# Two-level recursion for the m4 product extended to the opening pair of each column chunk, with its right-hand sums formed earlier

A Trainium2 kernel in Tile, reviewed for correctness before it was run.

## The reference

~~~python
import numpy as np
def setup_inputs():
    m, k, n = 4096, 4096, 4096
    return {
        "a": np.random.randn(m, k).astype(np.float32),
        "b": np.random.randn(k, n).astype(np.float32),
        "bias": np.random.randn(n).astype(np.float32),
    }
def reference(a: np.ndarray, b: np.ndarray, bias: np.ndarray) -> np.ndarray:
    return np.tanh(np.matmul(a, b) + bias)
import numpy as _np_drawn
_drawn = setup_inputs
def setup_inputs():
    _np_drawn.random.seed(43460892)
    return _drawn()
~~~

## The kernel before

This version passed the check below.

~~~python
from contextlib import ExitStack
import concourse.bass as bass
import concourse.tile as tile
from concourse import mybir
from concourse._compat import with_exitstack
from concourse.bass import ds
P = 128
QP = 32
NB = 512
NCW = 2 * NB
T = 16
TB = 4
TP = T // 2
PLAIN = 3
WARM = 8
fp32 = mybir.dt.float32
fp16 = mybir.dt.float16
bf16 = mybir.dt.bfloat16
ADD = mybir.AluOpType.add
SUB = mybir.AluOpType.subtract
MUL = mybir.AluOpType.mult
TANH = mybir.ActivationFunctionType.Tanh
COPY = mybir.ActivationFunctionType.Copy
PRODUCTS = {
    0: ("m2", "s2", "b11"),
    2: ("m5", "s5", "b22"),
    4: ("m3", "a11", "d3"),
    5: ("m1", "s1", "d1"),
    6: ("m4", "a22", "d4"),
    8: ("m6", "s6", "e6"),
    10: ("m7", "s7", "e7"),
}
SLOTS = 7
LEAD = 3
FIRST = {0: 6, 2: 0, 4: 4, 5: 5, 6: 2, 8: 8, 10: 10}
LAST = (ds(0, 384), ds(384, 128))
TWICE = {1: ("m3", "m4"), 2: ("m3", "m4"), 3: ("m3", "m4")}
TWO = {"m3": ("a11", "d3", "c", 0), "m4": ("a22", "d4", "d", 1)}
PLACE = {
    "m3": {"s2": 0, "s5": 1, "s1": 2, "s6": 3, "s7": 0},
    "m4": {"s2": 1, "s5": 2, "s1": 0, "s6": 3, "s7": 1},
}
OVER = {"e6": (0, 1), "e7": (1, 0)}
HALF = (ds(0, NB // 2), ds(NB // 2, NB // 2))
QUADS = ("a11", "a12", "a21", "a22")
ORDER = "ABCCBAABCCBAABCCBAABCCBA"
ROWS = {"A": (0, 1), "B": (2, 3), "C": (4, 5)}
CTILES = (("e7_2", "e6_2"), ("e7_3", "e6_3"))
@with_exitstack
def kernel_body(
    ctx: ExitStack,
    tc: tile.TileContext,
    a: bass.AP,
    b: bass.AP,
    bias: bass.AP,
    out: bass.AP,
):
    nc = tc.nc
    M, K = a.shape
    K2, N = b.shape
    assert (M, K, K2, N) == (4096, 4096, 4096, 4096)
    NC = N // NCW
    NP = M // (2 * P)
    KQ = K // 4
    singles = ctx.enter_context(tc.tile_pool(name="singles", bufs=1))
    bops = ctx.enter_context(tc.tile_pool(name="bops", bufs=1))
    quads = ctx.enter_context(tc.tile_pool(name="quads", bufs=2))
    sums = ctx.enter_context(tc.tile_pool(name="sums", bufs=3))
    wide = ctx.enter_context(tc.tile_pool(name="wide", bufs=8))
    temps = ctx.enter_context(tc.tile_pool(name="temps", bufs=2))
    outs = ctx.enter_context(tc.tile_pool(name="outs", bufs=3))
    psum = ctx.enter_context(tc.tile_pool(name="psum", bufs=1, space=bass.MemoryType.PSUM))
    dram = ctx.enter_context(tc.tile_pool(name="dram", bufs=1, space=bass.MemoryType.DRAM))
    ctx.enter_context(tc.manual_schedule())
    def tt(out_, in0, in1, op):
        nc.vector.tensor_tensor(out=out_, in0=in0, in1=in1, op=op)
    zeros = singles.tile([P, NB], fp16, name="zeros")
    ident = singles.tile([P, P], fp16, name="ident")
    scratch = [dram.tile([P, 4, T, P], fp16, name=f"scratch_{i}") for i in range(NP)]
    def bank(n, s, what):
        two = items[n][2] is not None
        if what == "w":
            return banks[5 + 2 * (n % 2)]
        if what == "z":
            return banks[4 + 2 * (n % 2) + (s if two else 0)]
        return banks[(0 if what == "d" else 2) + (s if two else n % 2)]
    items = []
    for c in range(NC):
        order = list(range(NP)) if c % 2 == 0 else list(range(NP - 1, -1, -1))
        duo = tuple(order[:2])
        if c > 0:
            items += [(c, duo, 0, True), (c, duo, 1, True)]
        items += [(c, (i,), None, False) for i in order[2 if c else PLAIN:-2]]
        duo = tuple(reversed(order[-2:]))
        if c < NC - 1:
            items += [(c, duo, 0, False), (c, duo, 1, False)]
        else:
            items += [(c, (i,), None, False) for i in order[-2:]]
    early = {*range(5, NP)}
    partner, twos = {}, {}
    for c in TWICE:
        alone = [
            n for n, item in enumerate(items)
            if item[0] == c and item[2] is None and (c > 1 or item[1][0] in early)
        ]
        alone = alone[: len(alone) // 2 * 2]
        partner.update(zip(alone[::2], alone[1::2]))
        twos.update({n: [i for i in TWICE[c] if i == "m3" or n > alone[1]] for n in alone})
    second = {v: k for k, v in partner.items()}
    def by_two(n, what):
        return what in twos.get(n, ())
    def again(n):
        return items[n][3]
    def stays(n):
        return n + 2 < len(items) and items[n + 2][3]
    def natural(n):
        c, pairs, part, _ = items[n]
        return not again(n) and (c == 0 or (c == 1 and pairs[0] not in early))
    def kept(n):
        c, pairs, part, _ = items[n]
        return natural(n) and (c == 1 or pairs[0] in early)
    nat, aset = {}, {}
    def load_nat(n, r):
        c, pairs, part, _ = items[n]
        for u in range(2):
            if n < LEAD:
                tl = wide.tile([P, 4, KQ // 2], fp16, name="nat", tag="wide")
                for q in (0, 2, 1, 3):
                    src = a[ds((2 * pairs[0] + r) * P, P), ds(q * KQ + u * KQ // 2, KQ // 2)]
                    nc.gpsimd.dma_start(
                        out=tl[ds(q * QP, QP), :, :],
                        in_=src.rearrange("(mb p) k -> p mb k", p=QP),
                    )
            elif part is None:
                tl = wide.tile([P, 2, KQ], fp16, name="nat", tag="wide")
                for q in (0, 2, 1, 3):
                    src = a[ds((2 * pairs[0] + r) * P + u * 2 * QP, 2 * QP), ds(q * KQ, KQ)]
                    nc.gpsimd.dma_start(
                        out=tl[ds(q * QP, QP), :, :],
                        in_=src.rearrange("(mb p) k -> p mb k", p=QP),
                    )
            else:
                tl = wide.tile([P, 4, KQ // 2], fp16, name="nat", tag="wide")
                for q in (0, 2, 1, 3):
                    src = a[ds((2 * pairs[u] + r) * P, P), ds(q * KQ + part * KQ // 2, KQ // 2)]
                    nc.gpsimd.dma_start(
                        out=tl[ds(q * QP, QP), :, :],
                        in_=src.rearrange("(mb p) k -> p mb k", p=QP),
                    )
            nat[n, r, u] = tl
    def quad(n, name):
        if name not in aset[n]:
            aset[n][name] = quads.tile([P, T, P], fp16, name=name, tag=name)
        return aset[n][name]
    def transpose(dst, src, lowest):
        nb, tb = src.shape[2], src.shape[3] // QP
        split = [(0, nb, "P mb b (t x) -> P mb b t x")]
        if lowest:
            split = [(0, 1, "P mb b (x t) -> P mb b t x"), (1, nb - 1, split[0][2])]
        for b0, n, order in split:
            if n:
                nc.vector.transpose(
                    dst[:, ds(b0 * tb, n * tb), :].rearrange(
                        "P (b t) (mb p) -> P mb b t p", t=tb, p=QP
                    ),
                    src[:, :, ds(b0, n), :].rearrange(order, t=tb),
                )
    def turn(n, name, u):
        c, pairs, part, _ = items[n]
        r, h = int(name[1]) - 1, int(name[2]) - 1
        src = nat[n, r, u].rearrange("P mb (b h k) -> P mb b h k", h=2, k=TB * QP)[:, :, :, h, :]
        if part is None and n >= LEAD:
            dst = quad(n, name)[:, :, ds(u * 2 * QP, 2 * QP)]
        else:
            dst = quad(n, name)[:, ds(u * TP, TP), :]
        transpose(dst, src, h == 0 and not part and not (u and n < LEAD))
    def stored(n, name):
        c, pairs, part, _ = items[n]
        i = QUADS.index(name)
        if part is None:
            return [(quad(n, name), scratch[pairs[0]][:, i, :, :])]
        return [
            (quad(n, name)[:, ds(s * TP, TP), :], scratch[p][:, i, ds(part * TP, TP), :])
            for s, p in enumerate(pairs)
        ]
    def keep(n, name):
        if kept(n):
            for here, there in stored(n, name):
                nc.sync.dma_start(out=there, in_=here)
    def fetch(n, name):
        for here, there in stored(n, name):
            nc.sync.dma_start(out=here, in_=there)
    def asum(n, name, half=None):
        s = aset[n]
        x, y = {
            "s2": ("a21", "a22"), "s5": ("a12", "a11"), "s1": ("a22", "a11"),
            "s6": ("a21", "a11"), "s7": ("a22", "a12"),
        }[name]
        over = {"s6": "a21", "s7": "a12"}.get(name)
        if half == 1:
            pass
        elif over is None or stays(n):
            s[name] = sums.tile([P, T, P], fp16, name=name, tag="sum")
        else:
            s[name] = s[over]
        ts_ = ds(0, T) if half is None else ds(half * TP, TP)
        tt(s[name][:, ts_], s[x][:, ts_], s[y][:, ts_], SUB)
    bop, raw = {}, {}
    side = bops.tile([P, TB, NCW], fp16, name="side", tag="side")
    def new_bop(name, blk):
        if blk == 0 and name in ("b11", "e6"):
            bop[name, blk] = side[:, :, ds(0 if name == "b11" else NB, NB)]
        else:
            bop[name, blk] = bops.tile([P, TB, NB], fp16, name=f"{name}_{blk}", tag=f"{name}_{blk}")
        return bop[name, blk]
    def load_b(dst, c, blk, h, j, nt=TB):
        off = b.offset + (2 * blk + h) * TB * QP * N + c * NCW + j * NB
        dx, dt = (1, QP) if h or blk else (TB, 1)
        for t in range(0, TB, nt):
            for q in (0, 2, 1, 3):
                src = bass.AP(
                    tensor=b.tensor, offset=off + (q * KQ + t * dt) * N,
                    ap=[[dx * N, QP], [dt * N, nt], [1, NB]],
                )
                nc.gpsimd.dma_start(out=dst[ds(q * QP, QP), ds(t, nt)], in_=src)
    def load_raw(name, c, blk):
        raw[name, blk] = wide.tile([P, TB, NB], fp16, name=name, tag="wide")
        nt = TB // 2 if c == 2 and name == "b21" else TB
        load_b(raw[name, blk], c, blk, *((0, 1) if name == "b12" else (1, 0)), nt)
    def load_op(name, c, blk):
        load_b(new_bop(name, blk), c, blk, *((0, 0) if name == "b11" else (1, 1)))
    def bsum(name, blk):
        x, y, op = {
            "d3": ("b12", "b22", ADD), "d1": ("b11", "b22", SUB), "d4": ("b11", "b21", ADD),
            "e6": ("b11", "b12", ADD), "e7": ("b21", "b22", ADD),
        }[name]
        x, y = (bop[i, blk] if (i, blk) in bop else raw[i, blk] for i in (x, y))
        tt(new_bop(name, blk), x, y, op)
    bias_bc = singles.tile([P, NCW], fp32, name="bias_bc")
    def load_bias(c):
        nb = NB if c == NC - 1 else NCW
        for n0 in range(0, NCW, nb):
            src = bias[ds(c * NCW + n0, nb)]
            nc.sync.dma_start(
                out=bias_bc[:, ds(n0, nb)],
                in_=bass.AP(tensor=src.tensor, offset=src.offset, ap=[[0, P], *src.ap]),
            )
    def bias_parts():
        x = bops.tile([2 * QP, 2, NB], fp32, name="x", tag="d1_1")
        parts = bops.tile([2 * QP, 3, NB], bf16, name="parts", tag="d4_1")
        pick = bops.tile([2 * QP, 2, P], bf16, name="pick", tag="e6_1")
        nc.vector.memset(zeros, 0.0)
        nc.vector.memset(ident, 1.0)
        nc.vector.memset(x[:, 0], 0.0)
        nc.sync.dma_start(out=x[::QP, 0], in_=bias[:NCW].rearrange("(j n) -> j n", n=NB))
        nc.vector.memset(pick, 0.0)
        for j in range(2):
            nc.vector.memset(pick[ds(j * QP, 1), j], 1.0)
        return x, parts, pick
    def split_bias(i, x, parts, pick):
        if i == 0:
            nc.vector.tensor_scalar(
                out=parts[:, 0], in0=x[:, 0], scalar1=3e38, scalar2=-3e38,
                op0=mybir.AluOpType.min, op1=mybir.AluOpType.max,
            )
            tt(x[:, 1], x[:, 0], parts[:, 0], SUB)
        else:
            nc.vector.tensor_copy(parts[:, 1], x[:, 1])
            tt(parts[:, 2], x[:, 1], parts[:, 1], SUB)
    def spread_bias(x, parts, pick):
        ps = [psum.tile([P, NB], fp32, name="spread", tag=f"ps_{4 + j}") for j in range(2)]
        for i in range(3):
            for j in range(2):
                nc.tensor.matmul(ps[j], pick[:, j], parts[:, i], start=i == 0, stop=i == 2)
        for j in range(2):
            nc.scalar.copy(bias_bc[:, ds(j * NB, NB)], ps[j])
    state, asides = {}, {}
    def last_product(n, left, right):
        c, (pair,), part, _ = items[n]
        st = state[n, 0]
        for to, half, queue in ((st["v"], LAST[0], nc.sync), (st["w"], LAST[1], nc.scalar)):
            for t in range(T):
                nc.tensor.matmul(
                    to[:, half], aset[n][left][:, t, :], bop[right, t // TB][:, t % TB, half],
                    start=False, stop=t == T - 1, skip_group_check=True,
                )
            o = new_out()
            nc.scalar.activation(o[:, half], to[:, half], TANH)
            queue.dma_start(
                out=out[ds((2 * pair + 1) * P, P), ds(c * NCW + NB + half.start, half.size)],
                in_=o[:, half],
            )
    def product(n, what, left, right):
        c, pairs, part, _ = items[n]
        for s, pair in enumerate(pairs):
            st = state.setdefault((n, s), {})
            where = {"m2": "z", "m5": "z", "m1": "z", "m7": "z", "m3": "c", "m4": "d", "m6": "v"}[what]
            if n < LEAD:
                where = {"m1": "w", "m7": "w"}.get(what, where)
            st[where] = bank(n, s, where)
            ts_ = range(T) if part is None else range(TP)
            for i, t in enumerate(ts_):
                at = aset[n][left][:, t + s * TP, :]
                tb = t if part is None else part * TP + t
                bt = bop[right, tb // TB][:, tb % TB, :]
                nc.tensor.matmul(
                    st[where], at, bt,
                    start=(what == "m2" or n < LEAD and what == "m1") and i == 0, stop=i == len(ts_) - 1,
                    skip_group_check=True,
                )
            if n < LEAD:
                lead_after(n, what, st)
            else:
                after(n, s, what, st)
    def store(o, pair, r, c, j):
        nc.sync.dma_start(
            out=out[ds((2 * pair + r) * P, P), ds(c * NCW + j * NB, NB)], in_=o
        )
    def new_out():
        return outs.tile([P, NB], fp32, name="o", tag="o")
    def result(src, *where):
        o = new_out()
        nc.scalar.activation(o, src, TANH)
        store(o, *where)
    def after(n, s, what, st):
        c, pairs, part, _ = items[n]
        pair = pairs[s]
        first, last = part in (None, 0), part in (None, 1)
        if what == "m2":
            add21 = bias_bc[:, :NB] if first else asides[pair][0]
            add12 = bias_bc[:, NB:] if first else asides[pair][1]
            st["d"] = bank(n, s, "d")
            if by_two(n, "m4"):
                st["ds"] = temps.tile([P, NB], fp32, name="ds", tag="ds")
                tt(st["ds"], st["z"], add21, ADD)
            else:
                tt(st["d"], st["z"], add21, ADD)
            st["s"] = temps.tile([P, NB], fp32, name="s", tag="sc")
            tt(st["s"], st["z"], add12, SUB)
        elif what == "m5":
            st["c"] = bank(n, s, "c")
            if by_two(n, "m3"):
                tt(st["s"], st["z"], st["s"], SUB)
                if n in second:
                    twice_after(n, "m3")
            else:
                tt(st["c"], st["z"], st["s"], SUB)
        elif what == "m3":
            if last:
                st["cs"] = temps.tile([P, NB], fp32, name="cs", tag="sc")
                nc.scalar.copy(st["cs"], st["c"])
                if not first:
                    tt(st["cs"], st["cs"], asides[pair][2], ADD)
                result(st["c"], pair, 0, c, 1)
            else:
                asides[pair] = [
                    tl[:, i]
                    for tl in (wide.tile([P, 2, NB], fp32, name="aside", tag="wide") for _ in range(2))
                    for i in range(2)
                ]
                nc.scalar.copy(asides[pair][1], st["c"])
        elif what == "m1":
            if last:
                st["v"] = bank(n, s, "v")
                if n in partner:
                    twice(n, "m3", 2)
                if n < len(items) - 1:
                    tt(st["v"], st["cs"], st["z"], SUB)
                else:
                    st["w"] = bank(n - 1, s, "z")
                    for to, half in ((st["v"], LAST[0]), (st["w"], LAST[1])):
                        tt(to[:, half], st["cs"][:, half], st["z"][:, half], SUB)
            else:
                st["v"] = bank(n, s, "v")
                nc.scalar.activation(st["v"], st["z"], COPY, scale=-1.0)
        elif what == "m4":
            if last:
                st["ds"] = temps.tile([P, NB], fp32, name="ds", tag="ds")
                nc.scalar.copy(st["ds"], st["d"])
                if not first:
                    tt(st["ds"], st["ds"], asides[pair][3], ADD)
                result(st["d"], pair, 1, c, 0)
            else:
                nc.scalar.copy(asides[pair][0], st["d"])
        elif what == "m6":
            if last:
                result(st["v"], pair, 1, c, 1)
            else:
                nc.scalar.copy(asides[pair][2], st["v"])
        else:
            if last:
                if n in twos and n + 2 < len(items) and not again(n + 2) and not natural(n + 2):
                    fetch(n + 2, "a12")
                o = new_out()
                tt(o, st["ds"], st["z"], SUB)
                nc.scalar.activation(o, o, TANH)
                store(o, pair, 0, c, 0)
            else:
                nc.scalar.activation(asides[pair][3], st["z"], COPY, scale=-1.0)
    lefts, rights, away = [], {}, {}
    def new_right(what, *names):
        for name in names:
            rights[what, name] = wide.tile([P, TP, NB // 2], fp16, name="g", tag="wide")
    def new_lefts():
        lefts[:] = [
            tl[:, ds(i * TP, TP)]
            for tl in (wide.tile([P, T, P], fp16, name="h", tag="wide") for _ in range(2))
            for i in range(2)
        ]
    def quarter(what, r, j, i):
        return bop[TWO[what][1], 2 * r + i][:, :, HALF[j]]
    def twice_right(what, name):
        x, y, op = {
            "d1": ((0, 0), (1, 1), SUB), "d4": ((0, 0), (1, 0), ADD), "d3": ((0, 1), (1, 1), ADD),
            "e6": ((0, 0), (0, 1), ADD), "e7": ((1, 0), (1, 1), ADD),
        }[name]
        over = OVER.get(name)
        for i in range(2):
            if (what, name) in rights:
                to = rights[what, name][:, ds(i * TB, TB)]
            else:
                to = quarter(what, *over, i)
            tt(to, quarter(what, *x, i), quarter(what, *y, i), op)
    def move(what, c, out_):
        for name, (r, j) in OVER.items():
            if out_:
                away[what, c, name] = dram.tile([P, TP, NB // 2], fp16, name=f"away_{what}_{c}_{name}")
            for i in range(2):
                there = away[what, c, name][:, ds(i * TB, TB)]
                here = quarter(what, r, j, i)
                nc.sync.dma_start(*(there, here) if out_ else (here, there))
    def twice_left(n, what, name):
        left = TWO[what][0]
        p, q = ([aset[i][left][:, ds(h * TP, TP)] for h in range(2)] for i in (n, partner[n]))
        x, y = {
            "s2": (q[0], q[1]), "s5": (p[1], p[0]), "s1": (q[1], p[0]),
            "s6": (q[0], p[0]), "s7": (p[1], q[1]),
        }[name]
        tt(lefts[PLACE[what][name]], x, y, SUB)
    def twice_clear(n, what):
        where = TWO[what][2]
        for i, j in ((n, 1), (partner[n], 0)):
            nc.scalar.copy(bank(i, 0, where)[:, HALF[j]], zeros[:, HALF[0]])
    def twice(n, what, group):
        left_, right_, where, wh = TWO[what]
        p, q = bank(n, 0, where), bank(partner[n], 0, where)
        w = banks[5 + 2 * (n % 2)][:, HALF[wh]]
        def one(to, left, right):
            over = OVER.get(right, right)
            for t in range(TP):
                if isinstance(left, str):
                    at = lefts[PLACE[what][left]][:, t]
                else:
                    at = aset[left[0]][left_][:, left[1] * TP + t]
                if (what, right) in rights:
                    bt = rights[what, right][:, t]
                else:
                    bt = quarter(what, *over, t // TB)[:, t % TB]
                nc.tensor.matmul(
                    to, at, bt, start=False, stop=t == TP - 1, skip_group_check=True
                )
        if group == 0:
            one(q[:, HALF[0]], "s2", (0, 0))
            one(p[:, HALF[1]], "s5", (1, 1))
            x = new_out()[:, HALF[0]]
            nc.scalar.copy(x, q[:, HALF[0]])
            tt(w, x, p[:, HALF[1]], ADD)
        elif group == 1:
            one(w, "s1", "d1")
            one(q[:, HALF[0]], (partner[n], 1), "d4")
            one(p[:, HALF[1]], (n, 0), "d3")
            x = new_out()[:, HALF[0]]
            nc.scalar.copy(x, w)
            tt(p[:, HALF[0]], q[:, HALF[0]], x, SUB)
            tt(q[:, HALF[1]], p[:, HALF[1]], x, SUB)
        if group in (2, 3):
            one(p[:, HALF[0]], "s7", "e7")
        if group in (2, 4):
            one(q[:, HALF[1]], "s6", "e6")
        if group in (2, 3):
            twice_after(n, what)
        if group in (2, 4) and what == "m4":
            twice_after(partner[n], what)
    def twice_after(n, what):
        c, (pair,), part, _ = items[n]
        st = state[n, 0]
        if what == "m3":
            st["cs"] = temps.tile([P, NB], fp32, name="cs", tag="sc")
            tt(st["cs"], st["c"], st["s"], ADD)
            result(st["cs"], pair, 0, c, 1)
        else:
            tt(st["ds"], st["ds"], st["d"], ADD)
            result(st["ds"], pair, 1, c, 0)
    def lead_bias(n):
        nc.scalar.copy(bank(n, 0, "d"), bias_bc[:, :NB])
    def set_aside(st):
        st["zs"] = temps.tile([P, NB], fp32, name="zs", tag="sc")
        nc.scalar.copy(st["zs"], st["z"])
    def lead_add(n):
        c, (pair,), part, _ = items[n]
        st = state[n, 0]
        if n == 0:
            set_aside(st)
        tt(st["d"], st["d"], st["zs"], ADD)
        st["ds"] = temps.tile([P, NB], fp32, name="ds", tag="ds")
        nc.scalar.copy(st["ds"], st["d"])
    def lead_after(n, what, st):
        c, (pair,), part, _ = items[n]
        if what == "m2":
            st["c"] = bank(n, 0, "c")
            tt(st["c"], bias_bc[:, NB:], st["z"], SUB)
            if n:
                set_aside(st)
        elif what == "m3":
            st["cs"] = temps.tile([P, NB], fp32, name="cs", tag="sc")
            nc.scalar.copy(st["cs"], st["c"])
            result(st["d"], pair, 1, c, 0)
        elif what == "m1":
            st["v"] = st["c"]
            tt(st["v"], st["cs"], st["w"], SUB)
        elif what == "m5":
            o = new_out()
            tt(o, st["cs"], st["z"], ADD)
            nc.scalar.activation(o, o, TANH)
            store(o, pair, 0, c, 1)
            tt(st["ds"], st["ds"], st["z"], SUB)
        elif what == "m6":
            result(st["v"], pair, 1, c, 1)
        elif what == "m7":
            o = new_out()
            tt(o, st["ds"], st["w"], SUB)
            nc.scalar.activation(o, o, TANH)
            store(o, pair, 0, c, 0)
    work = {}
    def at_slot(slot, f, *args):
        work.setdefault(slot, []).append((f, args))
    def prepare(n):
        s0 = SLOTS * (n - 1)
        part = items[n][2]
        if again(n):
            at_slot(s0, lambda: aset[n].update((i, aset[n - 2][i]) for i in QUADS))
        elif natural(n):
            loads = {0: (-5, -4), 1: (4, 5), 2: (6, 7)}.get(n, (s0 - 7, s0 - 4))
            for r in (1, 0):
                at_slot(loads[1 - r], load_nat, n, r)
                if n == 1 and r:
                    at_slot(loads[0], store_ends, "A")
            turns = {
                0: (("a22", (-2, -1)), ("a21", (-2, -1)), ("a11", (3, 3)), ("a12", (3, 4))),
                1: (("a22", (5, 6)), ("a21", (5, 6)), ("a11", (8, 9)), ("a12", (8, 9))),
                2: (("a22", (10, 10)), ("a21", (12, 12)), ("a11", (14, 14)), ("a12", (15, 15))),
                3: (("a22", (15, 15)), ("a21", (17, 17)), ("a11", (18, 18)), ("a12", (19, 19))),
            }.get(n, [(i, (s0 + x, s0 + y)) for i, (x, y) in {
                "a22": (0, 0), "a21": (2, 2), "a11": (3, 4), "a12": (5, 5)
            }.items()])
            for name, at in turns:
                at_slot(at[0], turn, n, name, 0)
            for name, at in turns:
                at_slot(at[1], turn, n, name, 1)
                if n == 0 and name == "a22":
                    at_slot(-1, asum, n, "s2", 0)
                if n:
                    at_slot(at[1], keep, n, name)
        else:
            behind = n - 2 in partner
            for name, at in (
                ("a22", 1 if behind and by_two(n - 2, "m4") else 0), ("a21", 1),
                ("a11", -1 if n in second else 0 if behind else 2), ("a12", 4),
            ):
                if name != "a12" or n - 2 not in twos:
                    at_slot(s0 + at, fetch, n, name)
        late = stays(n)
        end_ = n == len(items) - 1
        sums_at = {"s2": 4, "s5": 6, "s1": 9}
        sums_at["s6"] = 12 if late else 13 if end_ else 8
        sums_at["s7"] = 15 if late else 12 if end_ else 13
        if n == 0:
            at_slot(-1, asum, n, "s2", 1)
            sums_at = {"s1": 10, "s5": 11, "s6": 12, "s7": 13}
        elif n == 1:
            sums_at = {"s2": 6, "s1": 9, "s5": 9, "s6": 13, "s7": 15}
        elif n == 2:
            sums_at = {"s2": 6, "s1": 8, "s5": 9, "s6": 12, "s7": 13}
        elif n == 3:
            sums_at["s2"] = 3
        elif n - 2 in partner and by_two(n - 2, "m4"):
            sums_at["s2"] = 3
        if n - 2 in twos and n not in twos and part is None:
            sums_at["s5"] = 8
        for name, at in sums_at.items():
            at_slot(s0 + at, asum, n, name)
        if n < LEAD:
            at_slot(s0 + 11, lead_add, n)
            if n:
                at_slot(s0 + 4, lead_bias, n)
    def change(c, part, n):
        s0 = SLOTS * n
        blks = (2 * part, 2 * part + 1)
        for i, blk in enumerate(blks):
            at_slot(s0 + 1, load_op, "b11", c, blk)
            at_slot(s0 + 3, load_op, "b22", c, blk)
            at_slot(s0 + (4 if part else -3), load_raw, "b12", c, blk)
            at_slot(s0 + (8 if part else -2), load_raw, "b21", c, blk)
            s1 = s0 + 2 * part + i
            at_slot(s1 + 8, bsum, "d3", blk)
            at_slot(s1 + 9, bsum, "e6", blk)
            at_slot(s1 + 11, bsum, "d1", blk)
            at_slot(s1 + 12, bsum, "d4", blk)
            at_slot(s1 + 13, bsum, "e7", blk)
    mb = {}
    def opening_b(i, *js):
        for j in js or (0, 1):
            name = f"b{i % 2 + 1}{j + 1}"
            if i % 2 == j:
                load_op(name, 0, i // 2)
            else:
                load_raw(name, 0, i // 2)
    def right(kt, j):
        i, t = divmod(kt, TB)
        name = f"b{i % 2 + 1}{j + 1}"
        return (bop if i % 2 == j else raw)[name, i // 2][:, t, :]
    def down(m, j, k0, k1, fresh=False, stop=False):
        for kt in range(k0, k1):
            nc.tensor.matmul(
                mb[m % 4, j], aq[m, kt // T][:, kt % T, :], right(kt, j),
                start=fresh and kt == k0, stop=stop and kt == k1 - 1, skip_group_check=True,
            )
    aq = {}
    for h in range(2):
        for m in range(4):
            aq[m, h] = quads.tile([P, T, P], fp16, name=f"o{QUADS[m]}", tag=QUADS[m])
        for m in ROWS["C"]:
            aq[m, h] = bops.tile([P, T, P], fp16, name="ao", tag=CTILES[h][m - 4])
    rest = [(temps, "sc"), (temps, "ds"), (outs, "o"), (temps, "sc"), (temps, "ds"), (outs, "o"), (outs, "o")]
    taken = [0]
    def narrow(name):
        pool, tag = rest[taken[0] % len(rest)]
        taken[0] += 1
        return pool.tile([P, NB], fp32, name=name, tag=tag)
    spill = {}
    def put_aside(m, j):
        spill[m, j] = narrow("spill")
        nc.scalar.copy(spill[m, j], mb[m % 4, j])
    def bring_back(m, j):
        nc.scalar.copy(mb[m % 4, j], spill.pop((m, j)))
    def add_bias(m, aside):
        for j in range(2):
            to = spill[m, j] if aside else mb[m, j]
            tt(to, to, bias_bc[:, ds(j * NB, NB)], ADD)
    landed = {}
    def land(key, m, k0, nk, nrow=2):
        tl = sums.tile([P, 4 * nrow, nk * QP], fp16, name="land", tag="sum")
        for q in (0, 2, 1, 3):
            src = a[ds(m * P, nrow * P), ds(q * KQ + k0 * QP, nk * QP)]
            nc.gpsimd.dma_start(
                out=tl[ds(q * QP, QP)], in_=src.rearrange("(mb p) k -> p mb k", p=QP)
            )
        landed[key] = (tl, m, k0, nk)
    def turn_in(key, rows, k0=None, nk=None):
        tl, m0, l0, ln = landed[key]
        k0, nk = (l0, ln) if k0 is None else (k0, nk)
        for m in rows:
            src = tl[:, ds(4 * (m - m0), 4), ds((k0 - l0) * QP, nk * QP)]
            transpose(
                aq[m, k0 // T][:, ds(k0 % T, nk), :],
                src.rearrange("P mb (b k) -> P mb b k", k=min(nk, TB) * QP), k0 == 0,
            )
    def fill(n, w):
        ps = psum.tile([P, NB], fp32, name="warm", tag="ps_3")
        for i in range(n):
            nc.tensor.matmul(
                ps[:, ds(0, w)], zeros[:, :P], zeros[:, :w], start=i == 0, stop=i == n - 1
            )
    first = sums.tile([P, 4, 4, TB * QP], fp16, name="first", tag="sum")
    coarse = [bops.tile([P, 4, TB * QP], fp32, name="coarse", tag=t) for t in ("d3_1", "d3_2")]
    def load_first(m, queue, out_):
        src = a[ds(m * P, P), :].rearrange("p (q k) -> p q k", q=4)[:, :, ds(0, TB * QP)]
        queue.dma_start(out=out_, in_=src)
    load_first(0, nc.sync, coarse[0])
    load_first(1, nc.scalar, coarse[1])
    bias_tiles = bias_parts()
    fill(WARM, NB)
    load_first(2, nc.gpsimd, first[:, 2])
    nc.gpsimd.affine_select(
        out=ident, in_=ident, compare_op=mybir.AluOpType.is_equal, fill=0.0,
        base=0, pattern=[[-1, P]], channel_multiplier=1,
    )
    load_first(3, nc.gpsimd, first[:, 3])
    new_bop("b11", 0)
    raw["b12", 0] = side[:, :, ds(NB, NB)]
    for t in range(0, TB, 2):
        for q in (0, 2, 1, 3):
            src = bass.AP(
                tensor=b.tensor, offset=b.offset + (q * KQ + t) * N,
                ap=[[TB * N, QP], [N, 2], [1, NCW]],
            )
            nc.gpsimd.dma_start(out=side[ds(q * QP, QP), ds(t, 2), :], in_=src)
    land("C0", 4, 0, TP)
    opening_b(1)
    land("B1", 2, TB, TP)
    def turn_first(m, copy):
        if m < 2:
            copy(first[:, m], coarse[m])
        if m == 0:
            split_bias(0, *bias_tiles)
        tp = psum.tile([P, TB, P], fp16, name="tp", tag=f"ps_{4 + m}")
        for t in range(TB):
            nc.tensor.transpose(tp[:, t, :], first[:, m, :].rearrange("P q (x t) -> P t (q x)", t=TB)[:, t], ident)
        for t in range(0, TB, 2):
            copy(aq[m, 0][:, ds(t, 2), :], tp[:, ds(t, 2), :])
    turn_first(0, nc.vector.tensor_copy)
    fill(1, NB)
    turn_first(1, nc.scalar.copy)
    fill(3, NB)
    split_bias(1, *bias_tiles)
    turn_first(2, nc.vector.tensor_copy)
    fill(1, NB)
    turn_first(3, nc.scalar.copy)
    spread_bias(*bias_tiles)
    fill(2, NB)
    land("A1", 0, TB, TP)
    opening_b(2)
    for m in range(4):
        for j in range(2):
            mb[m, j] = psum.tile([P, NB], fp32, name=f"ps_{2 * m + j}", tag=f"ps_{2 * m + j}")
    banks = [mb[i] for i in ((3, 0), (0, 0), (2, 1), (1, 0), (2, 0), (0, 1), (3, 1), (1, 1))]
    ends = {}
    def end(m, j):
        if m in ROWS["C"]:
            if m not in ends:
                ends[m] = wide.tile([P, 2, NB], fp32, name="ends", tag="wide")
            o = ends[m][:, j]
        else:
            ends[m, j] = o = narrow("o") if m in ROWS["B"] or (m, j) == (0, 1) else new_out()
        nc.scalar.activation(o, mb[m % 4, j], TANH)
    def store_ends(g):
        for j in range(2):
            for m in reversed(ROWS[g]):
                nc.gpsimd.dma_start(
                    out=out[ds(m * P, P), ds(j * NB, NB)],
                    in_=ends[m][:, j] if g == "C" else ends[m, j],
                )
    def visit(v):
        g = ORDER[v]
        i = ORDER[:v].count(g)
        rows = ROWS[g]
        across = [(m, j) for j in range(2) for m in rows]
        if v == 0:
            for m in range(4):
                for j in range(2):
                    down(m, j, 0, 2, True)
        if i == 0 and g in "AB":
            for m, j in across:
                down(m, j, 2, TB, stop=True)
                if g == "A":
                    put_aside(m, j)
            return
        leaves = g != "B" and g != ORDER[v + 1]
        if i == 7:
            across = [(m, j) for j in range(2) for m in reversed(rows)]
        for m, j in across if v > 4 else [(m, j) for m in rows for j in range(2)]:
            down(m, j, TB * i, TB * (i + 1), i == 0, leaves or i == 7)
            if i == 7:
                end(m, j)
                if (m, j) == (3, 0):
                    lead_bias(0)
                if g == "B":
                    bring_back(*next(iter(spill)))
            elif leaves:
                put_aside(m, j)
            other = m + 4 if g == "A" else m - 4
            if leaves and i < 7 and (other, j) in spill:
                bring_back(other, j)
    def last_visit(j):
        for m in ROWS["A"]:
            down(m, j, 7 * TB, 8 * TB, stop=True)
            end(m, j)
    for slot, f, *args in (
        (-22, turn_in, "C0", (4, 5)),
        (-21, add_bias, 2, False), (-21, add_bias, 3, False),
        (-20, add_bias, 0, True), (-20, add_bias, 1, True),
        (-20, land, "C2", 4, TP, TP), (-20, opening_b, 3),
        (-19, turn_in, "B1", (2,), TB, 2), (-19, turn_in, "B1", (2,), TB + 2, 2),
        (-19, turn_in, "B1", (3,), TB, TB),
        (-18, turn_in, "A1", (0,), TB, 2), (-18, turn_in, "A1", (0,), TB + 2, 2),
        (-18, turn_in, "A1", (1,), TB, TB), (-18, turn_in, "A1", (0, 1), TP, TB),
        (-17, turn_in, "B1", (2, 3), TP, TB),
        (-17, land, "B3", 2, 3 * TB, TP), (-17, land, "A3", 0, 3 * TB, TP), (-17, opening_b, 4),
        (-17, add_bias, 4, True), (-17, add_bias, 5, True), (-17, bsum, "d4", 0),
        (-16, turn_in, "C2", (4, 5)),
        (-15, land, "C4", 4, T, TP), (-15, opening_b, 5),
        (-15, bsum, "d3", 0), (-15, bsum, "e6", 0), (-14, bsum, "d1", 0), (-14, bsum, "e7", 0),
        (-13, turn_in, "B3", (2, 3), 3 * TB, TB), (-13, turn_in, "B3", (2, 3), T, TB),
        (-13, turn_in, "A3", (0, 1), 3 * TB, TB), (-13, turn_in, "A3", (0, 1), T, TB),
        (-12, land, "B5", 2, 5 * TB, TP), (-12, land, "A5", 0, 5 * TB, TP), (-12, opening_b, 6),
        (-12, bsum, "d4", 1), (-12, bsum, "d3", 1), (-11, bsum, "e6", 1), (-11, bsum, "d1", 1),
        (-10, turn_in, "C4", (4, 5)), (-10, bsum, "e7", 1),
        (-9, land, "C6", 4, 6 * TB, TP), (-9, opening_b, 7),
        (-9, bsum, "d4", 2), (-8, bsum, "d3", 2), (-8, bsum, "e6", 2),
        (-7, turn_in, "B5", (2, 3)), (-7, turn_in, "A5", (0, 1)),
        (-6, land, "AB7", 0, 7 * TB, TB, 4),
        (-6, bsum, "d1", 2), (-6, bsum, "e7", 2),
        (-4, turn_in, "C6", (4, 5)),
        (-3, bsum, "d4", 3), (-3, bsum, "d3", 3), (-3, bsum, "d1", 3),
        (-2, turn_in, "AB7", (2, 3)),
        (0, turn_in, "AB7", (0, 1)), (0, bsum, "e6", 3), (1, bsum, "e7", 3),
        (0, store_ends, "B"), (7, store_ends, "C"),
    ):
        at_slot(slot, f, *args)
    for n in range(len(items)):
        aset[n] = {}
        prepare(n)
    for c in range(1, NC):
        n = next(n for n in range(len(items)) if items[n][0] == c)
        change(c, 0, n - 2)
        change(c, 1, n - 1)
        at_slot(SLOTS * (n - 1) + 3, load_bias, c)
    for c in TWICE:
        s0 = SLOTS * next(n for n in range(len(items)) if items[n][0] == c)
        at_slot(s0 + 10, rights.clear)
        at_slot(s0 + 10, new_right, "m3", "d1", "d4", "d3")
        for i, name in enumerate(("d1", "d4", "d3", "e6", "e7")):
            at_slot(s0 + 10 + i, twice_right, "m3", name)
        at_slot(s0 + 10, new_right, "m4", "d1")
        at_slot(s0 + 14, new_right, "m4", "d4", "d3")
        for at, name in ((15, "d1"), (16, "d4"), (17, "d3"), (28, "e6"), (29, "e7")):
            at_slot(s0 + at, twice_right, "m4", name)
        at_slot(s0 + 14, new_lefts)
        if c < NC - 1:
            s1 = SLOTS * max(n for n in partner if items[n][0] == c)
            for what, there, back in (("m3", 6, 13 if c == 1 else 6), ("m4", 10, 14)):
                at_slot(s0 + there, move, what, c, True)
                at_slot(s1 + back, move, what, c, False)
    groups = {}
    for n in partner:
        s0 = SLOTS * n
        for name, at in (("s2", 1), ("s5", 1), ("s1", 2), ("s6", 3), ("s7", 4)):
            at_slot(s0 + at, twice_left, n, "m3", name)
        at_slot(s0 + 2, twice_clear, n, "m3")
        groups[s0 + 2] = (n, "m3", 0)
        groups[s0 + 4] = (n, "m3", 1)
        if by_two(n, "m4"):
            for name, at in (("s2", 4), ("s5", 5), ("s1", 6), ("s6", 6), ("s7", 7)):
                at_slot(s0 + at, twice_left, n, "m4", name)
            at_slot(s0 + 5, twice_clear, n, "m4")
            groups[s0 + 6] = (n, "m4", 0)
            groups[s0 + 7] = (n, "m4", 1)
            if partner[n] == len(items) - 1:
                groups[s0 + 8] = (n, "m4", 3)
                groups[s0 + 13] = (n, "m4", 4)
            else:
                groups[s0 + 8] = (n, "m4", 2)
    for slot in range(1 - len(ORDER), SLOTS * len(items) + 4):
        for f, args in work.get(slot, ()):
            f(*args)
        if slot < 0:
            visit(slot + len(ORDER) - 1)
        elif slot == 3:
            last_visit(0)
            last_visit(1)
        for pos, p in PRODUCTS.items():
            n, r = divmod(slot - pos, SLOTS)
            if r == 0 and 0 <= n < len(items):
                if n < LEAD:
                    product(n, *PRODUCTS[FIRST[pos]])
                elif p[0] in ("m3", "m4") and by_two(n, p[0]):
                    pass
                elif n < len(items) - 1 or p[0] not in ("m6", "m7"):
                    product(n, *p)
                elif p[0] == "m6":
                    product(n, *PRODUCTS[10])
                else:
                    last_product(n, *PRODUCTS[8][1:])
        if slot in groups:
            twice(*groups[slot])
_INS = ['a', 'b', 'bias']
_OUTS = [((4096, 4096), 'float32')]
def kernel(**inputs):
    import numpy as _np
    import concourse.bacc as _bacc
    import concourse.tile as _tile
    from concourse import mybir as _mybir
    from concourse.bass_utils import run_bass_kernel_spmd as _run
    nc = _bacc.Bacc("TRN2", target_bir_lowering=False, num_devices=1)
    arrays, args = {}, []
    for name in _INS:
        a = _np.ascontiguousarray(inputs[name])
        if a.dtype.kind in "iu":
            a = a.astype(_np.int64)
        arrays[f"in_{name}_dram"] = a
        args.append(nc.dram_tensor(f"in_{name}_dram", a.shape, _mybir.dt.from_np(a.dtype), kind="ExternalInput").ap())
    for i, (shape, dtype) in enumerate(_OUTS):
        dt = _mybir.dt.from_np(_np.dtype(dtype))
        args.append(nc.dram_tensor(f"out_{i}_dram", shape, dt, kind="ExternalOutput").ap())
    with _tile.TileContext(nc) as tc:
        kernel_body(tc, *args)
    r = _run(nc, [arrays], core_ids=[0])
    got = tuple(r.results[0][f"out_{i}_dram"] for i in range(len(_OUTS)))
    return got[0]
~~~

## The change

The kernel computes tanh(a @ b + bias) with a seven-product block recursion, and for paired row blocks it applies a second level to products m3 and m4. Until now the first pair of each chunk used the second level only for m3. This version uses it for m4 there too, which saves matmuls, and forms the m4 sums e6 and e7 ten slots earlier so that they are ready. The pair's first block keeps its partial sum in PSUM until both "ds" buffers are free, and `late_sum` then copies it to SBUF.

~~~diff
--- before.py
+++ after.py
@@ -96,17 +96,18 @@
             items += [(c, duo, 0, False), (c, duo, 1, False)]
         else:
             items += [(c, (i,), None, False) for i in order[-2:]]
     early = {*range(5, NP)}
-    partner, twos = {}, {}
+    partner, twos, opens = {}, {}, []
     for c in TWICE:
         alone = [
             n for n, item in enumerate(items)
             if item[0] == c and item[2] is None and (c > 1 or item[1][0] in early)
         ]
         alone = alone[: len(alone) // 2 * 2]
         partner.update(zip(alone[::2], alone[1::2]))
-        twos.update({n: [i for i in TWICE[c] if i == "m3" or n > alone[1]] for n in alone})
+        twos.update((n, TWICE[c]) for n in alone)
+        opens.append(alone[0])
     second = {v: k for k, v in partner.items()}
     def by_two(n, what):
         return what in twos.get(n, ())
     def again(n):
@@ -329,9 +330,9 @@
         if what == "m2":
             add21 = bias_bc[:, :NB] if first else asides[pair][0]
             add12 = bias_bc[:, NB:] if first else asides[pair][1]
             st["d"] = bank(n, s, "d")
-            if by_two(n, "m4"):
+            if by_two(n, "m4") and n not in opens:
                 st["ds"] = temps.tile([P, NB], fp32, name="ds", tag="ds")
                 tt(st["ds"], st["z"], add21, ADD)
             else:
                 tt(st["d"], st["z"], add21, ADD)
@@ -419,9 +420,12 @@
             if (what, name) in rights:
                 to = rights[what, name][:, ds(i * TB, TB)]
             else:
                 to = quarter(what, *over, i)
-            tt(to, quarter(what, *x, i), quarter(what, *y, i), op)
+            engine = nc.vector
+            engine.tensor_tensor(
+                out=to, in0=quarter(what, *x, i), in1=quarter(what, *y, i), op=op
+            )
     def move(what, c, out_):
         for name, (r, j) in OVER.items():
             if out_:
                 away[what, c, name] = dram.tile([P, TP, NB // 2], fp16, name=f"away_{what}_{c}_{name}")
@@ -490,8 +494,12 @@
             result(st["cs"], pair, 0, c, 1)
         else:
             tt(st["ds"], st["ds"], st["d"], ADD)
             result(st["ds"], pair, 1, c, 0)
+    def late_sum(n):
+        st = state[n, 0]
+        st["ds"] = temps.tile([P, NB], fp32, name="ds", tag="ds")
+        nc.scalar.copy(st["ds"], st["d"])
     def lead_bias(n):
         nc.scalar.copy(bank(n, 0, "d"), bias_bc[:, :NB])
     def set_aside(st):
         st["zs"] = temps.tile([P, NB], fp32, name="zs", tag="sc")
@@ -822,9 +830,9 @@
         for i, name in enumerate(("d1", "d4", "d3", "e6", "e7")):
             at_slot(s0 + 10 + i, twice_right, "m3", name)
         at_slot(s0 + 10, new_right, "m4", "d1")
         at_slot(s0 + 14, new_right, "m4", "d4", "d3")
-        for at, name in ((15, "d1"), (16, "d4"), (17, "d3"), (28, "e6"), (29, "e7")):
+        for at, name in ((15, "d1"), (16, "d4"), (17, "d3"), (18, "e6"), (19, "e7")):
             at_slot(s0 + at, twice_right, "m4", name)
         at_slot(s0 + 14, new_lefts)
         if c < NC - 1:
             s1 = SLOTS * max(n for n in partner if items[n][0] == c)
@@ -838,8 +846,10 @@
             at_slot(s0 + at, twice_left, n, "m3", name)
         at_slot(s0 + 2, twice_clear, n, "m3")
         groups[s0 + 2] = (n, "m3", 0)
         groups[s0 + 4] = (n, "m3", 1)
+        if n in opens:
+            at_slot(s0 + 4, late_sum, n)
         if by_two(n, "m4"):
             for name, at in (("s2", 4), ("s5", 5), ("s1", 6), ("s6", 6), ("s7", 7)):
                 at_slot(s0 + at, twice_left, n, "m4", name)
             at_slot(s0 + 5, twice_clear, n, "m4")
~~~

## The check

The check is the build for the chip, then a run in the instruction-level simulator with its race detector on. The run must end, and the outputs must be finite and agree with the reference within bounds. The ways it can end:

A. it passes
B. a data race: two accesses to the same memory (SBUF, PSUM or DRAM) that nothing orders, a PSUM bank conflict among them
C. a semaphore race: a wait that different increments can meet, or an increment or clear that is not ordered with a wait and can change what the wait sees
D. deadlock or hang: instructions wait on each other for ever, whether the build finds the cycle, the simulator stops, or the run times out
E. NaN or inf turns up in an output or on the way
F. wrong values: finite, but they differ from the reference by more than the check allows
G. a read of memory that was never written or still holds another tile's data, or an access out of bounds
H. the build refuses the kernel: no space, an operand or instruction that the hardware rules do not allow, or a check of the builder such as low-precision accumulation
I. the chip stops the program with an error

## The review, before the run

The item list puts the openers at n = 15, 31 and 47, each following a two-pair item. Slots below are for chunk 1 (n = 13 starts at slot 91, n = 15 at 105). Chunks 2 and 3 repeat the pattern, with the same bank parity because every opener is odd.

**d4 quarters overwritten earlier (least trusted place).** e6 replaces quarter (0,1) at slot 109 and e7 replaces (1,0) at 110; they used to do so at 119 and 120.
- Plain m4 readers: n = 13 at slot 97 and n = 14 at 104. n = 15 and 16 no longer run plain m4, because `by_two` skips them.
- Second-level readers: "d4" reads (1,0) at 107 and "d3" reads (0,1) at 108, both earlier on the same engine.
- The copy to DRAM is issued at 101, after the last d4 `bsum` at 99. Tile makes the overwrite wait for those DMA reads. Sync-queue entries ahead of the copy wait at most on products near their own slot, so the new wait closes no cycle.
- The return copy at 161 follows the last m4 group of the chunk at 155 and precedes plain m4 of n = 23 at 167. Chunk 3 needs no copy: every item from 47 on is paired.

**Operands ready.** m4 groups run at 111, 112 and 113. d1, d4 and d3 are written at 106 to 108, and e6 and e7 at 109 and 110. All precede use.

**"ds" buffers (bufs=2).** n = 14 takes both at 104 and last reads them in m7 at 108. An allocation in m2 of n = 15 at 105 would need a buffer that the same Vector queue frees only later. The `n not in opens` branch avoids that, and `late_sum` allocates at 109. n = 16 allocates at 112, and n = 17 at 119, after m7 of n = 15 at 115.

**PSUM d banks.** n = 15 writes banks[1] at 105, after n = 14 evacuated it at 104. `late_sum` reads it on ScalarE at 109, and `twice_clear` overwrites half of it at 110 on the same engine. No matmul targets it in between. n = 16 is not in `opens`, so its m2 at 112 writes SBUF and does not destroy the group already accumulating in banks[0]. Group 1 rewrites the two uncleared halves before group 2 adds to them.

**Written bits.** `start=True` after the opening touches only z banks. Banks 0 and 1 keep their bits set. Bank 7, which holds `w`, was written over all columns by n = 13, so accumulation onto engine-written values holds.

**lefts.** Place 1 is rewritten at 109 (m3 s5 used at 107). Place 2 is rewritten at 110 (m3 s1 used at 109). Places 0 and 3 are rewritten at 111 (used at 110). Place 1 is rewritten again at 112 (m4 s2 used at 111). Safe.

**a22 quads (bufs=2).** The second level needs a22 of n = 15 through slot 112. `1 if behind and by_two(n - 2, "m4") else 0` moves the fetch for n = 17 from 112 to 113. Its s2 moves to 115, ahead of m2 at 119, and the "sum" buffer it takes was last read at 112. a22 of n = 16 is replaced at 119.

**Sync-queue cycles.** The a21 fetch at 113 waits for m6 of n = 15 in that slot. Work leading to m6 needs only stores queued before the fetch. The later pairs already follow this pattern.

**outs and wide.** The two extra `x` tiles are consumed inside their group. First writes of "g" and "h" tiles have not moved.

**Python and operands.** `twos.update` receives valid pairs. The `engine = nc.vector` rewrite is equivalent. `late_sum` is an fp32 PSUM-to-SBUF copy, and each Vector add takes at most one PSUM input.

**Numerics.** Six more blocks use the second level for m4 (28 become 34). Per-block error matches blocks already accepted.

Chances: A 89%, B 2%, C 1%, D 3%, E 0.5%, F 3%, G 1%, H 0.5%, I 0%.
Forecast: A

## The result

The version passed the check.

## An earlier try

An earlier version of this change deadlocked:

~~~text
DeadlockException: Deadlock detected!
Tile ds_3768 (needed by I-3769, InstTensorTensor from kernel.py::76) is waiting for a slot of tag 'ds' (without tag= or offset=, a tile's tag is its name) of pool 'temps' (bufs=2); all of that tag's slots are held by ds_3724, ds_3738.
If the tiles on a line above must be live at the same time, raise bufs= for their tag or give some of them another tag.
  line 898, in kernel: with _tile.TileContext(nc) as tc:
~~~

From that version to this one:

~~~diff
--- before.py
+++ after.py
@@ -97,7 +97,7 @@
         else:
             items += [(c, (i,), None, False) for i in order[-2:]]
     early = {*range(5, NP)}
-    partner, twos = {}, {}
+    partner, twos, opens = {}, {}, []
     for c in TWICE:
         alone = [
             n for n, item in enumerate(items)
@@ -106,6 +106,7 @@
         alone = alone[: len(alone) // 2 * 2]
         partner.update(zip(alone[::2], alone[1::2]))
         twos.update((n, TWICE[c]) for n in alone)
+        opens.append(alone[0])
     second = {v: k for k, v in partner.items()}
     def by_two(n, what):
         return what in twos.get(n, ())
@@ -330,7 +331,7 @@
             add21 = bias_bc[:, :NB] if first else asides[pair][0]
             add12 = bias_bc[:, NB:] if first else asides[pair][1]
             st["d"] = bank(n, s, "d")
-            if by_two(n, "m4"):
+            if by_two(n, "m4") and n not in opens:
                 st["ds"] = temps.tile([P, NB], fp32, name="ds", tag="ds")
                 tt(st["ds"], st["z"], add21, ADD)
             else:
@@ -494,6 +495,10 @@
         else:
             tt(st["ds"], st["ds"], st["d"], ADD)
             result(st["ds"], pair, 1, c, 0)
+    def late_sum(n):
+        st = state[n, 0]
+        st["ds"] = temps.tile([P, NB], fp32, name="ds", tag="ds")
+        nc.scalar.copy(st["ds"], st["d"])
     def lead_bias(n):
         nc.scalar.copy(bank(n, 0, "d"), bias_bc[:, :NB])
     def set_aside(st):
@@ -842,6 +847,8 @@
         at_slot(s0 + 2, twice_clear, n, "m3")
         groups[s0 + 2] = (n, "m3", 0)
         groups[s0 + 4] = (n, "m3", 1)
+        if n in opens:
+            at_slot(s0 + 4, late_sum, n)
         if by_two(n, "m4"):
             for name, at in (("s2", 4), ("s5", 5), ("s1", 6), ("s6", 6), ("s7", 7)):
                 at_slot(s0 + at, twice_left, n, "m4", name)
~~~

## Which parts matter

Each of these was run through the same check:

- the change without its part at lines 108 to 108 (from `twos.update({n: [i for i in TWICE[c] if i == "m3" or n > alone[1]] for`) of the kernel before: gave wrong values ("output 0 (4096, 4096): relative error 1.903e-01 (under 2e-2 is asked for); farthest at (512, 2051): -1.0 for 1.0")
- the change without its part at lines 333 to 333 (from `if by_two(n, "m4"):`) of the kernel before: deadlocked ("DeadlockException: Deadlock detected! / Tile ds_3768 (needed by I-3769, InstTensorTensor from kernel.py::76) is waiting for a slot of tag 'ds' (without tag= or offset=, a tile's tag is its name) of pool 'temps' (bufs=2); all of that tag's slots are held by ds_3724, ds_3738. / If the tiles on a line above must be live at the same time, raise bufs= for their tag or give some of them another tag.")

## Why

The opening pairs are n = 15, 31 and 47. For n = 15 the item starts at slot 105, and n = 14, a two-pair item, starts at slot 98. The other openers repeat this layout.

**"ds" slots.** This place is decided by runs.
- Code order: m4 of n = 14 at slot 104 takes both buffers of tag 'ds' (bufs=2), one per pair. m2 of n = 15 follows at slot 105. The last reads of the two holders, `tt(o, st["ds"], st["z"], SUB)` in m7 of n = 14, come at slot 108.
- If m2 writes a "ds" tile, that Vector instruction waits for a slot. Only Vector reads that come after it in code order release one, so neither side can move.
- The earlier try did this and deadlocked. The run without the part at line 333 deadlocked with the same message, although `late_sum` was present.
- `if by_two(n, "m4") and n not in opens:` sends the opener's sum to PSUM instead. `at_slot(s0 + 4, late_sum, n)` takes the slot at 109, after both readers.

**The d bank of the opener.** The sum stays in banks[1] from 105 until it is copied out.
- `late_sum` reads the bank at 109. `at_slot(s0 + 5, twice_clear, n, "m4")` clears half of it at 110, also on ScalarE.
- A copy placed after the clear would lose that half (not run).

**The partner.** `opens.append(alone[0])` names only the first of the pair.
- m2 of n = 16 at 112 therefore writes SBUF.
- Had n = 16 been listed too, `tt(st["d"], st["z"], add21, ADD)` would overwrite banks[0], where group 0 had already accumulated at 111 (not run).

**The d4 quarters.** e6 and e7 now replace quarters (0,1) and (1,0) of d4 at slots 109 and 110 instead of 119 and 120.
- Plain m4 of n = 15 and n = 16 would read those quarters at 111 and 118. `twos.update((n, TWICE[c]) for n in alone)` removes these reads.
- The run without the part at line 108 kept them and gave wrong values, farthest at (512, 2051). Row 512 is in the upper row block of pair 2. Column 2051 is column 3 of chunk 2. That block is n = 31, the opener of chunk 2. Its upper-left result is built from "ds", which holds m4, and column 3 lies in the half that e7 overwrites.
- "d4" and "d3" read the quarters at 107 and 108, before the overwrites on the same engine. The copy to DRAM is issued at 101.
- The m4 group that uses e6 and e7 runs at 113. At the old slots the sums would come too late for it (not run).

**Operand reuse.** The a22 fetch of n = 17 moves from 112 to 113 by `1 if behind and by_two(n - 2, "m4") else 0`. The last readers of a22 of n = 15, the "d3" group and s7, are at 112.

**Not settled.** No run shows how much room `late_sum` has on either side. No run leaves out `late_sum` or the earlier e6 and e7 alone. The rewrite with `engine = nc.vector` issues the same addition, so it decides nothing. The actual error of the passing run is not shown, nor is any gain in time.

## On a chip

The second-level groups use `start=False` and accumulate onto values written by ScalarE and VectorE. The Trainium skill's page "PSUM — Partial Sum Buffer" says this adds only where the written bit is set, and that a mistake gives wrong numbers without an error, so a chip run should be compared with the reference. Nothing shown gives the timing on a chip or the gain from the saved matmuls.

## The review in hindsight

The forecast was right, and two of its steps are confirmed by runs. On "ds" it said that an allocation in m2 of n = 15 at 105 "would need a buffer that the same Vector queue frees only later". That is the deadlock of the earlier try and of the run without the changed condition. On the d4 quarters it noted that n = 15 and 16 "no longer run plain m4, because `by_two` skips them". Restoring those products gave wrong values in a block that an opener computes.

It also saw why only the first of the pair is in `opens`, which no run tests.

One step is weaker than the rest. The sync-queue paragraphs close the chance of a cycle with "wait at most on products near their own slot" and "The later pairs already follow this pattern". An opener follows a two-pair item, which later pairs do not, and that difference is exactly what broke the earlier try. The queue entries around slots 101 to 113 should have been listed in order. The pass supports the conclusion.

## What to carry to other kernels

When a scheme already used by later loop trips is extended to the first one, recount the slots held by whatever comes before it: here a two-pair item held both "ds" buffers, and an earlier allocation deadlocked. If the writer waiting for a slot stands ahead of the holders' last readers on one in-order engine, one way out is to move the allocation past those readers and keep the value elsewhere meanwhile; then check what else writes there before it is copied. When an in-place overwrite moves earlier, list every remaining reader of the old contents; restoring two such readers in each of the three chunks gave wrong values.
